# A change to a kernel

A Trainium2 kernel in Tile. Each change is traced through the code before it is run; then its result is given, and at the end why.

## The inputs

From the reference program:

~~~python
D_MODEL = 1024
BATCH = 1
SEQ = 512
DEPTH = 2
N_MIXERS = 2
N_RET = (DEPTH + 1) // 2
N_FOX = DEPTH // 2
D_PLE = 256
D_FF = 2816
EPS = 1e-6
RET_DK = 256
RET_HEADS = D_MODEL // RET_DK
RET_DV = 2 * RET_DK
RET_CHUNK = 128
ROPE_BASE = 10000.0
RET_IN = RET_HEADS * (2 * RET_DK + 2 * RET_DV)
FOX_DH = 64
FOX_HEADS = D_MODEL // FOX_DH
FOX_BLOCK = 128
FOX_IN = 3 * FOX_HEADS * FOX_DH + FOX_HEADS
kernel_name = "hybrid_retention_forgetting_attention_macaron"
_drawn_inputs = setup_inputs
def setup_inputs(seed: int = 0) -> dict:
    key = jax.random.key(seed)
    ks = jax.random.split(key, 14)
    f32 = jnp.float32
    nrm = lambda k, shape, fan: jax.random.normal(k, shape, f32) * (fan ** -0.5)
    return {
        "x": jax.random.normal(ks[0], (BATCH, SEQ, D_MODEL), f32),
        "p": jax.random.normal(ks[1], (DEPTH, BATCH, SEQ, D_PLE), f32),
        "norm_w": 1.0 + 0.02 * jax.random.normal(ks[2], (DEPTH, 4, D_MODEL), f32),
        "ffn_w_in": nrm(ks[3], (DEPTH, 2, D_MODEL, 2 * D_FF), D_MODEL),
        "ffn_w_out": nrm(ks[4], (DEPTH, 2, D_FF, D_MODEL), D_FF),
        "ret_w_in": nrm(ks[5], (N_RET, D_MODEL, RET_IN), D_MODEL),
        "ret_gn_w": 1.0 + 0.02 * jax.random.normal(ks[6], (N_RET, RET_HEADS, RET_DV), f32),
        "ret_w_out": nrm(ks[7], (N_RET, RET_HEADS * RET_DV, D_MODEL), RET_HEADS * RET_DV),
        "fox_w_in": nrm(ks[8], (N_FOX, D_MODEL, FOX_IN), D_MODEL),
        "fox_b_f": jax.random.uniform(ks[9], (N_FOX, FOX_HEADS), f32, 1.0, 4.0),
        "fox_w_out": nrm(ks[10], (N_FOX, D_MODEL, D_MODEL), D_MODEL),
        "ple_w_proj": nrm(ks[11], (DEPTH, D_PLE, D_MODEL), D_PLE),
        "ple_w_gate": nrm(ks[12], (DEPTH, D_MODEL, D_MODEL), D_MODEL),
        "final_norm_w": 1.0 + 0.02 * jax.random.normal(ks[13], (D_MODEL,), f32),
    }
def setup_inputs(seed=0):
    import zlib
    import numpy as np
    out = dict(_drawn_inputs(seed))
    spreads = {}
    factors = {}
    for name, (base, spread) in spreads.items():
        noise = np.random.default_rng([zlib.crc32(name.encode()), seed]).standard_normal(out[name].shape)
        drawn = base * np.exp(spread * noise) if base else spread * noise
        out[name] = __import__('jax').numpy.asarray(drawn.astype(out[name].dtype))
    for name, factor in factors.items():
        out[name] = (out[name] * factor).astype(out[name].dtype)
    return out
~~~

## The kernel

This version passes the check below. Parts that the changes do not touch are left out, as marked.

~~~python
import math
from contextlib import ExitStack
import numpy as np
import concourse.bass as bass
import concourse.tile as tile
from concourse import mybir
from concourse._compat import with_exitstack
from concourse.masks import make_identity
F32 = mybir.dt.float32
F32R = mybir.dt.float32r
AF = mybir.ActivationFunctionType
ALU = mybir.AluOpType
AX = mybir.AxisListType
P = 128
S = 512
D = 1024
KB = D // P
NT = S // P
DFF = 2816
NF = DFF // P
EPS = 1e-6
# ... lines 22 to 34 stand in the diff
            hi = self.split_pool.tile([P, 1024], F32R, name="whi")
# ... lines 36 to 45 stand in the diff
        self.used += 1
        return self.ready[self.used - 1]
@with_exitstack
def trunk(ctx, tc, a):
    nc = tc.nc
    ctx.enter_context(tc.manual_schedule(engines={mybir.EngineType.PE}))
    const = ctx.enter_context(tc.tile_pool(name="const", bufs=1))
    hpool = ctx.enter_context(tc.tile_pool(name="hpool", bufs=1))
    hnpool = ctx.enter_context(tc.tile_pool(name="hnpool", bufs=KB))
    wraw = ctx.enter_context(tc.tile_pool(name="wraw", bufs=3))
    wsplit = ctx.enter_context(tc.tile_pool(name="wsplit", bufs=LOOKAHEAD + 1))
    tmp = ctx.enter_context(tc.tile_pool(name="tmp", bufs=7))
    stat = ctx.enter_context(tc.tile_pool(name="stat", bufs=1))
    psum = ctx.enter_context(tc.tile_pool(name="psum", bufs=8, space=bass.MemoryType.PSUM))
    dram = ctx.enter_context(tc.tile_pool(name="dram", bufs=1, space=bass.MemoryType.DRAM))
    W = Weights(nc, wraw, wsplit)
    ffn_src = []
    for i in range(4):
        ins = [(a["ffn_w_in"][i, m], a["ffn_w_in"][i, NF + m]) for m in range(NF)]
        outs = [
            [a["ffn_w_out"][i, m][:, k0 * P : k1 * P] for k0, k1 in ((0, 8), (8, 16), (16, 22))]
            for m in range(KB)
        ]
        ffn_src.append((ins, outs))
    ret_qk = [[a["ret_qk"][c] for c in (2 * h, 2 * h + 1, 8 + 2 * h, 9 + 2 * h)] for h in range(RH)]
# ... lines 71 to 77 stand in the diff
    ple_p = [[a["ple_proj"][l, c] for c in range(2)] for l in range(2)]
    def plan_ffn(i):
        for g, u in ffn_src[i][0]:
            W.plan += [g, u]
        for cs in ffn_src[i][1]:
            W.plan += cs
    def plan_ple(l):
        for m in range(KB):
            if m % 4 == 0:
                W.plan.append(ple_p[l][m // 4])
            W.plan.append(ple_g[l][m])
# ... lines 89 to 135 stand in the diff
            nc.vector.tensor_tensor(out=lo, in0=src, in1=hi.bitcast(F32), op=ALU.subtract)
        else:
            nc.scalar.activation(hi, src, AF.Identity, scale=scale)
            nc.vector.scalar_tensor_tensor(
                out=lo, in0=src, scalar=scale, in1=hi.bitcast(F32), op0=ALU.mult, op1=ALU.subtract
            )
    def mm3(out, wh, wl, xh, xl, first, last):
# ... lines 143 to 171 stand in the diff
            for j in range(NT):
                nc.tensor.matmul(
                    total[:, 2 * j : 2 * j + 2], self.acc[:, j * P : (j + 1) * P], ones[:, 0:2],
                    start=True, stop=True,
                )
            self.c = stat.tile([P, NT], F32, name="cols")
            rsqrt(self.c, total[:, 0 : 2 * NT : 2], 1.0 / D, cols=True)
            return self.c
    def rsqrt(out, src, scale, cols=False):
        if cols:
            n = out.shape[1]
            v, t = (stat.tile([P, n], F32, name=x)[:, :] for x in ("cv", "ct"))
        else:
            v, t = temp(), temp()
        nc.vector.tensor_scalar(out=v, in0=src, scalar1=scale, scalar2=EPS, op0=ALU.mult, op1=ALU.add)
        nc.scalar.activation(t, v, AF.Sqrt)
        nc.vector.reciprocal(out, t)
        nc.vector.tensor_tensor(out=t, in0=out, in1=out, op=ALU.mult)
        nc.vector.tensor_tensor(out=t, in0=t, in1=v, op=ALU.mult)
        nc.vector.tensor_scalar(out=t, in0=t, scalar1=-0.5, scalar2=1.5, op0=ALU.mult, op1=ALU.add)
        nc.vector.tensor_tensor(out=out, in0=out, in1=t, op=ALU.mult)
    def proj(src, n):
        wh, wl = W.take(src)
        o = bank()
        for k in range(KB):
# ... lines 197 to 214 stand in the diff
                ahi.append(hi)
# ... lines 216 to 223 stand in the diff
                    finish(*held)
                held = (g, u)
            finish(*held)
            for m, cs in enumerate(outs):
                o = bank()
                k = 0
                for c in cs:
                    wh, wl = W.take(c)
                    for j in range(c.shape[1] // P):
# ... lines 233 to 242 stand in the diff
                o = bank()
# ... lines 244 to 250 stand in the diff
        os = [bank() for _ in range(NT)]
        for c in range(4):
            wh, wl = W.take(srcs[c])
            for j in range(2):
                k = 2 * c + j
                js = slice(j * S, (j + 1) * S)
                for t in range(NT):
                    ts_ = slice(t * P, (t + 1) * P)
# ... lines 259 to 263 left out
    def retention(n, nxt):
        with tc.tile_pool(name="ret", bufs=1, reuse_waits="tile") as pool:
            cs = pool.tile([P, S], F32, name="cos")
# ... lines 267 to 270 left out
            def rotate(x1, x2):
                out = []
                for s, (p, q, op) in enumerate(((cs, sn, ALU.subtract), (sn, cs, ALU.add))):
                    t1, t2 = temp(), temp()
                    nc.vector.tensor_tensor(out=t1, in0=x1, in1=p, op=ALU.mult)
                    nc.vector.tensor_tensor(out=t2, in0=x2, in1=q, op=ALU.mult)
                    nc.vector.tensor_tensor(out=t1, in0=t1, in1=t2, op=op)
                    hi = pool.tile([P, S], F32R, name="qkhi", bufs=4)
                    lo = pool.tile([P, S], F32R, name="qklo", bufs=4)
# ... lines 280 to 286 stand in the diff
                    nc.scalar.activation(sq, os[d], AF.Square)
                    if acc is None:
                        acc = sq
                    else:
# ... lines 291 to 298 stand in the diff
                rn = pool.tile([P, S], F32, name="rn")
                rsqrt(rn, r2, 1.0 / S)
                nc.vector.tensor_tensor(out=rn, in0=rn, in1=n.r, op=ALU.mult)
                return rn
            y = None
            for hd in range(RH):
                dk = pool.tile([P, S], F32, name="decay", bufs=2)
# ... lines 306 to 319 left out
                    hi = pool.tile([P, S], F32R, name="vhi", bufs=NT)
                    lo = pool.tile([P, S], F32R, name="vlo", bufs=NT)
# ... lines 322 to 324 left out
                for j in range(NT):
                    w = S - j * P
                    s = bank()
                    for b in range(2):
                        ks, qs = slice(j * P, (j + 1) * P), slice(j * P, S)
                        mm3(s[:, :w], kk[b][0][:, ks], kk[b][1][:, ks], q[b][0][:, qs], q[b][1][:, qs],
                            b == 0, b == 1)
                    t1 = temp()
                    nc.vector.scalar_tensor_tensor(
                        out=t1[:, :w], in0=s[:, :w], scalar=rk2[:, j : j + 1], in1=dk[:, :w],
                        op0=ALU.mult, op1=ALU.mult,
                    )
                    hi = pool.tile([P, w], F32R, name=f"uhi{j}")
# ... lines 338 to 379 stand in the diff
                    nc.vector.scalar_tensor_tensor(
                        out=t1, in0=os[d], scalar=gnw[:, 4 * hd + d : 4 * hd + d + 1], in1=rn,
# ... lines 382 to 541 stand in the diff
                t1 = temp()
                nc.sync.dma_start(out=t1, in_=pv[b])
                hi = pool.tile([P, S], F32R, name=f"phi{b}")
                lo = pool.tile([P, S], F32R, name=f"plo{b}")
# ... lines 546 to 577 stand in the diff
    ple(0, norms[3], norms[4])
# ... lines 579 to 593 stand in the diff
    ang = (np.arange(S, dtype=np.float32)[None, :] * inv[:, None]).astype(np.float32).astype(np.float64)
    rot = np.stack([np.cos(ang), np.sin(ang)]).astype(np.float32)
    lg = np.log1p(-np.exp2(-5.0 - np.arange(RH)))
    d = np.arange(S)[None, :] - np.arange(P)[:, None]
    decay = np.where(d[None] >= 0, np.exp(lg[:, None, None] * np.maximum(d, 0)[None]), 0.0) / 16.0
    return rot, decay.astype(np.float32)
def _layout(x, p, norm_w, ffn_w_in, ffn_w_out, ret_w_in, ret_gn_w, ret_w_out,
            fox_w_in, fox_b_f, fox_w_out, ple_w_proj, ple_w_gate, final_norm_w):
    c = np.ascontiguousarray
    def tiles(w):
# ... lines 604 to 611 left out
    small = np.concatenate(
# ... lines 613 to 618 left out
        axis=1,
    )
    wi, wo = ffn_w_in.reshape(4, D, 2 * DFF), ffn_w_out.reshape(4, DFF, D)
    rw, fx = ret_w_in[0], fox_w_in[0]
    rot, decay = _constants()
    return {
# ... lines 625 to 627 left out
        "rot": rot,
        "decay": decay,
        "ffn_w_in": np.stack([tiles(wi[i]) for i in range(4)]),
        "ffn_w_out": np.stack([tiles(wo[i]) for i in range(4)]),
        "ret_qk": c(tiles(rw[:, :2048])),
        "ret_v": c(wide(rw[:, 2048:4096])),
        "ret_g": c(tiles(rw[:, 4096:])),
# ... lines 635 to 641 stand in the diff
            [
                ple_w_proj[i].reshape(2, P, 2, 4, P).transpose(2, 1, 3, 0, 4).reshape(2, P, 1024)
                for i in range(2)
            ]
        ),
    }
def kernel(**inputs):
# ... lines 649 to 652 left out
    aps = {
        k: nc.dram_tensor(f"in_{k}", v.shape, mybir.dt.from_np(v.dtype), kind="ExternalInput").ap()
        for k, v in arrays.items()
    }
    aps["outT"] = nc.dram_tensor("outT", (D, S), F32, kind="ExternalOutput").ap()
# ... lines 658 to 661 left out
~~~

## The check

Each version is built for the chip and then run in the instruction-level simulator with its race detector on. The run must end, and the outputs must be finite and agree with the reference within bounds. A version can fail by a data race, a semaphore race, a deadlock, NaN or inf, wrong values, a read of memory that it has not written, or a refusal by the build. The simulator fills memory that was never written with NaN and refuses most reads of bytes that still belong to an earlier tile. Tile gives a tile its slot at its first write; tiles of one tag take their slots in the order in which the code first writes them, while other ready work may be reordered; a deadlock over slots is found when the kernel is built. The race detector takes semaphore waits and drains, with what follows from them, as order. Queue order serves between TensorE's matmuls and transposes, except in the row-tile case below; on another engine it does not order a compute instruction's write after an earlier compute instruction's read, whatever the distance. It also counts as data races, when nothing orders them, two engines on one PSUM bank and 32-partition quadrant, reads included; two matmuls from different row tiles of one tiling mode into one bank and quadrant; and two Pool instructions in which different Q7 cores both read or both write the same 16 partitions, the cores being counted from each operand's start partition. A wait on an engine's compute instruction covers its earlier compute instructions. Most reads of SBUF or PSUM bytes last written under another tensor's name are refused, padding included.

## Change 1, to the kernel above

~~~diff
--- before.py
+++ after.py
@@ -22,13 +22,16 @@
 RH = 4
 FH = 16
 LOOKAHEAD = 3
+KEPT = 6
 class Weights:
     def __init__(self, nc, raw_pool, split_pool):
         self.nc, self.raw_pool, self.split_pool = nc, raw_pool, split_pool
         self.plan, self.ready, self.used = [], [], 0
+        self.low = nc.vector
+        self.limit = None
     def emit(self, upto):
         nc = self.nc
-        while len(self.ready) < min(upto, len(self.plan)):
+        while len(self.ready) < min(upto, self.limit):
             src = self.plan[len(self.ready)]
             n = src.shape[1]
             raw = self.raw_pool.tile([P, 1024], F32, name="wraw")
@@ -36,10 +39,30 @@
             lo = self.split_pool.tile([P, 1024], F32R, name="wlo")
             nc.sync.dma_start(out=raw[:, :n], in_=src)
             nc.scalar.copy(hi[:, :n], raw[:, :n])
-            nc.vector.tensor_tensor(
+            self.low.tensor_tensor(
                 out=lo[:, :n], in0=raw[:, :n], in1=hi[:, :n].bitcast(F32), op=ALU.subtract
             )
             self.ready.append((hi, lo))
+    def emit_parts(self, count, width):
+        nc = self.nc
+        tiles = [
+            (
+                self.raw_pool.tile([P, 1024], F32, name="wraw"),
+                self.split_pool.tile([P, 1024], F32R, name="whi"),
+                self.split_pool.tile([P, 1024], F32R, name="wlo"),
+            )
+            for _ in range(count)
+        ]
+        for c in range(0, 1024, width):
+            cs = slice(c, c + width)
+            for src, (raw, hi, lo) in zip(self.plan, tiles):
+                nc.sync.dma_start(out=raw[:, cs], in_=src[:, cs])
+                nc.vector.tensor_copy(hi[:, cs], raw[:, cs])
+                nc.vector.tensor_tensor(
+                    out=lo[:, cs], in0=raw[:, cs], in1=hi[:, cs].bitcast(F32), op=ALU.subtract
+                )
+            yield
+        self.ready += [(hi, lo) for _, hi, lo in tiles]
     def take(self, src):
         assert self.plan[self.used] is src
         self.emit(self.used + 1 + LOOKAHEAD)
@@ -71,7 +94,7 @@
     ret_v = [[a["ret_v"][h][:, c * 1024 : (c + 1) * 1024] for c in range(4)] for h in range(RH)]
     ret_g = [[a["ret_g"][4 * h + c] for c in range(4)] for h in range(RH)]
     ret_o = [[a["ret_o"][h, c] for c in range(4)] for h in range(RH)]
-    fox_qk = [[a["fox_qk"][p], a["fox_qk"][8 + p]] for p in range(8)]
+    fox_qk = [[a["fox_qk"][8 + p], a["fox_qk"][p]] for p in range(8)]
     fox_v = [[a["fox_v"][h][:, c * 1024 : (c + 1) * 1024] for c in range(4)] for h in range(2)]
     fox_o = [[a["fox_o"][h, c] for c in range(4)] for h in range(2)]
     ple_g = [[a["ple_gate"][l, m] for m in range(KB)] for l in range(2)]
@@ -89,47 +112,43 @@
     plan_ffn(0)
     for h in range(RH):
         W.plan += ret_qk[h] + ret_v[h]
-        if h == 0:
-            W.plan += ret_g[0]
-        else:
-            W.plan += ret_o[h - 1] + ret_g[h]
-    W.plan += ret_o[RH - 1]
+        if 0 < h < RH - 1:
+            W.plan += ret_o[h - 1]
+        W.plan += ret_g[h]
+    W.plan += ret_o[RH - 2] + ret_o[RH - 1]
     plan_ffn(1)
     plan_ple(0)
     plan_ffn(2)
-    W.plan += fox_v[0] + fox_qk[0]
+    W.plan.append(a["fox_f"])
+    W.plan += fox_v[0]
     for p in range(8):
-        if p < 7:
-            W.plan += fox_qk[p + 1]
-        else:
-            W.plan += fox_o[0]
-        if p == 4:
+        W.plan += fox_qk[p]
+        if p == 5:
             W.plan += fox_v[1]
-    W.plan += fox_o[1]
+    W.plan += fox_o[0] + fox_o[1]
     plan_ffn(3)
     plan_ple(1)
+    W.limit = len(W.plan) - KEPT
     h = [hpool.tile([P, S], F32, name=f"h{b}") for b in range(KB)]
     small = const.tile([P, 89], F32, name="small")
-    nc.sync.dma_start(out=small, in_=a["small"])
+    nc.scalar.dma_start(out=small, in_=a["small"])
     nw = lambda n: small[:, n * 8 : n * 8 + 8]
     fw = small[:, 64:72]
     gnw = small[:, 72:88]
     bf = small[0:FH, 88:89]
     xv = a["xT"].rearrange("(b p) t -> b p t", p=P)
-    for b in range(2):
-        nc.sync.dma_start(out=h[b], in_=xv[b])
-    W.emit(1)
-    for b in range(2, 5):
-        nc.sync.dma_start(out=h[b], in_=xv[b])
-    W.emit(2)
-    for b in range(5, KB):
-        nc.sync.dma_start(out=h[b], in_=xv[b])
+    for b in range(KB):
+        nc.scalar.dma_start(out=h[b], in_=xv[b])
     ones = const.tile([P, P], F32, name="ones")
     nc.vector.memset(ones, 1.0)
+    ones_r = const.tile([P, P], F32R, name="ones_r")
+    nc.vector.memset(ones_r.bitcast(F32), 1.0)
+    ident = const.tile([P, P], F32, name="ident")
+    make_identity(nc, ident)
     def bank():
         return psum.tile([P, S], F32, name="bank")
-    def temp():
-        return tmp.tile([P, S], F32, name="tmp")
+    def temp(dtype=F32):
+        return tmp.tile([P, S], dtype, name="tmp")
     def split(src, hi, lo, scale=None):
         if scale is None:
             nc.scalar.copy(hi, src)
@@ -143,29 +162,37 @@
         nc.tensor.matmul(out, wh, xh, start=first, stop=False)
         nc.tensor.matmul(out, wh, xl, start=False, stop=False)
         nc.tensor.matmul(out, wl, xh, start=False, stop=last)
+    def over_features(acc):
+        hi, lo = temp(F32R), temp(F32R)
+        split(acc, hi, lo)
+        total = bank()
+        nc.tensor.matmul(total, ones_r, hi, start=True, stop=False)
+        nc.tensor.matmul(total, ones_r, lo, start=False, stop=True)
+        return total
     class Norm:
-        def __init__(self, gain, split_it=True):
-            self.gain, self.split_it = gain, split_it
-            self.hi, self.lo, self.acc = [], [], None
+        def __init__(self, gain):
+            self.gain, self.hi, self.lo, self.acc = gain, [], [], None
+        def halves(self, b):
+            hi = hnpool.tile([P, S], F32R, name="hnhi")
+            lo = hnpool.tile([P, S], F32R, name="hnlo")
+            split(h[b], hi, lo, self.gain[:, b : b + 1])
+            self.hi.append(hi)
+            self.lo.append(lo)
+        def square(self, b, ts_=slice(0, S)):
+            if self.acc is None:
+                self.acc = stat.tile([P, S], F32, name="acc")
+            if b == 0:
+                nc.scalar.activation(self.acc[:, ts_], h[b][:, ts_], AF.Square)
+            else:
+                sq = temp()[:, ts_]
+                nc.scalar.activation(sq, h[b][:, ts_], AF.Square)
+                nc.gpsimd.tensor_tensor(out=self.acc[:, ts_], in0=self.acc[:, ts_], in1=sq, op=ALU.add)
         def block(self, b):
-            if self.split_it:
-                hi = hnpool.tile([P, S], F32R, name="hnhi")
-                lo = hnpool.tile([P, S], F32R, name="hnlo")
-                split(h[b], hi, lo, self.gain[:, b : b + 1])
-                self.hi.append(hi)
-                self.lo.append(lo)
-            if b == 0:
-                self.acc = stat.tile([P, S], F32, name="acc")
-                nc.scalar.activation(self.acc, h[b], AF.Square)
-            else:
-                sq = temp()
-                nc.scalar.activation(sq, h[b], AF.Square)
-                nc.gpsimd.tensor_tensor(out=self.acc, in0=self.acc, in1=sq, op=ALU.add)
+            self.halves(b)
+            self.square(b)
         def rows(self):
             self.r = stat.tile([P, S], F32, name="rows")
-            total = bank()
-            nc.tensor.matmul(total, ones, self.acc, start=True, stop=True)
-            rsqrt(self.r, total, 1.0 / D)
+            rsqrt(self.r, over_features(self.acc), 1.0 / D)
             return self.r
         def columns(self):
             total = bank()
@@ -197,18 +224,15 @@
             ks = slice(k * P, (k + 1) * P)
             mm3(o, wh[:, ks], wl[:, ks], n.hi[k], n.lo[k], k == 0, k == KB - 1)
         return o
-    def residual(b, o, scale):
-        nc.vector.scalar_tensor_tensor(out=h[b], in0=o, scalar=scale, in1=h[b], op0=ALU.mult, op1=ALU.add)
     def ffn(i, n, nxt):
         ins, outs = ffn_src[i]
         with tc.tile_pool(name=f"ffn{i}", bufs=NF, reuse_waits="tile") as pool:
             ahi, alo = [], []
             def finish(g, u):
-                tg, tu, sg = temp(), temp(), temp()
-                nc.vector.tensor_tensor(out=tg, in0=g, in1=n.r, op=ALU.mult)
-                nc.scalar.activation(sg, tg, AF.Silu)
-                nc.vector.tensor_tensor(out=tu, in0=u, in1=n.r, op=ALU.mult)
-                nc.vector.tensor_tensor(out=sg, in0=sg, in1=tu, op=ALU.mult)
+                sg = temp()
+                nc.vector.tensor_tensor(out=sg, in0=g, in1=n.r, op=ALU.mult)
+                nc.scalar.activation(sg, sg, AF.Silu)
+                nc.vector.tensor_tensor(out=sg, in0=u, in1=sg, op=ALU.mult)
                 hi = pool.tile([P, S], F32R, name="ahi")
                 lo = pool.tile([P, S], F32R, name="alo")
                 split(sg, hi, lo)
@@ -216,8 +240,16 @@
                 alo.append(lo)
             held = None
             for m, (gs, us) in enumerate(ins):
-                g = proj(gs, n)
-                u = proj(us, n)
+                if i == 0 and m == 0:
+                    (gh, gl), (uh, ul) = W.take(gs), W.take(us)
+                    g, u = bank(), bank()
+                    for k in range(KB):
+                        ks = slice(k * P, (k + 1) * P)
+                        mm3(g, gh[:, ks], gl[:, ks], n.hi[k], n.lo[k], k == 0, k == KB - 1)
+                        mm3(u, uh[:, ks], ul[:, ks], n.hi[k], n.lo[k], k == 0, k == KB - 1)
+                else:
+                    g = proj(gs, n)
+                    u = proj(us, n)
                 if m == 0:
                     n.rows()
                 else:
@@ -233,10 +265,14 @@
                         js = slice(j * P, (j + 1) * P)
                         mm3(o, wh[:, js], wl[:, js], ahi[k], alo[k], k == 0, k == NF - 1)
                         k += 1
-                residual(m, o, 0.5)
+                t1 = temp()
+                nc.vector.scalar_tensor_tensor(
+                    out=t1, in0=o, scalar=0.5, in1=n.r, op0=ALU.mult, op1=ALU.mult
+                )
+                nc.vector.tensor_tensor(out=h[m], in0=h[m], in1=t1, op=ALU.add)
                 nxt.block(m)
-    def out_part(srcs, yhi, ylo, nxt):
-        for c in range(4):
+    def out_part(srcs, yhi, ylo, nxt, chunks=range(4)):
+        for c in chunks:
             wh, wl = W.take(srcs[c])
             for j in range(2):
                 m = 2 * c + j
@@ -244,7 +280,7 @@
                 for k in range(4):
                     ks = slice((4 * j + k) * P, (4 * j + k + 1) * P)
                     mm3(o, wh[:, ks], wl[:, ks], yhi[k], ylo[k], k == 0, k == 3)
-                residual(m, o, 1.0)
+                nc.vector.tensor_tensor(out=h[m], in0=o, in1=h[m], op=ALU.add)
                 if nxt is not None:
                     nxt.block(m)
     def v_part(srcs, n):
@@ -280,7 +316,7 @@
                     split(t1, hi, lo)
                     out.append((hi, lo))
                 return out
-            def normed(os, hd):
+            def squares(os):
                 acc = None
                 for d in range(4):
                     sq = temp()
@@ -291,8 +327,7 @@
                         nc.gpsimd.tensor_tensor(out=acc, in0=acc, in1=sq, op=ALU.add)
                 return acc
             def head_scale(acc):
-                total = bank()
-                nc.tensor.matmul(total, ones, acc, start=True, stop=True)
+                total = over_features(acc)
                 r2 = temp()
                 nc.vector.tensor_tensor(out=r2, in0=total, in1=n.r, op=ALU.mult)
                 nc.vector.tensor_tensor(out=r2, in0=r2, in1=n.r, op=ALU.mult)
@@ -338,42 +373,34 @@
                     lo = pool.tile([P, w], F32R, name=f"ulo{j}")
                     split(t1[:, :w], hi, lo)
                     u.append((hi, lo))
-                def gates():
-                    sg = []
-                    for c in range(4):
-                        g = proj(ret_g[hd][c], n)
-                        if c == 1 and hd > 0:
-                            yield None
-                        t1 = temp()
-                        nc.vector.tensor_tensor(out=t1, in0=g, in1=n.r, op=ALU.mult)
-                        s_ = pool.tile([P, S], F32, name="sg", bufs=4)
-                        nc.scalar.activation(s_, t1, AF.Silu)
-                        sg.append(s_)
-                    yield sg
-                def pv():
-                    os = []
-                    for d in range(4):
-                        o = bank()
-                        ds_ = slice(d * P, (d + 1) * P)
-                        for j in range(NT):
-                            mm3(o[:, j * P : S], v[j][0][:, ds_], v[j][1][:, ds_], u[j][0], u[j][1],
-                                j == 0, j == NT - 1)
-                        os.append(o)
-                    return os
-                if hd == 0:
-                    (sg,) = gates()
-                    os = pv()
-                    acc = normed(os, hd)
-                    pending = (os, acc, sg)
-                    rn = head_scale(acc)
-                else:
+                sg = []
+                def gate(c):
+                    g = proj(ret_g[hd][c], n)
+                    t1 = temp()
+                    nc.vector.tensor_tensor(out=t1, in0=g, in1=n.r, op=ALU.mult)
+                    s_ = pool.tile([P, S], F32, name="sg", bufs=4)
+                    nc.scalar.activation(s_, t1, AF.Silu)
+                    sg.append(s_)
+                early = 0 if 0 < hd < RH - 1 else 2
+                if not early:
                     out_part(ret_o[hd - 1], y[0], y[1], None)
-                    os = pv()
-                    acc = normed(os, hd)
-                    it = gates()
-                    next(it)
-                    rn = head_scale(acc)
-                    sg = next(it)
+                for c in range(early):
+                    gate(c)
+                os = []
+                for d in range(4):
+                    o = bank()
+                    ds_ = slice(d * P, (d + 1) * P)
+                    for j in range(NT):
+                        mm3(o[:, j * P : S], v[j][0][:, ds_], v[j][1][:, ds_], u[j][0], u[j][1],
+                            j == 0, j == NT - 1)
+                    os.append(o)
+                acc = squares(os)
+                gate(early)
+                rn = head_scale(acc)
+                for c in range(early + 1, 4):
+                    gate(c)
+                if hd == RH - 1:
+                    out_part(ret_o[hd - 1], y[0], y[1], None)
                 y = ([], [])
                 for d in range(4):
                     t1 = temp()
@@ -382,160 +409,199 @@
                         op0=ALU.mult, op1=ALU.mult,
                     )
                     nc.vector.tensor_tensor(out=t1, in0=t1, in1=sg[d], op=ALU.mult)
-                    hi = pool.tile([P, S], F32R, name="yhi", bufs=4)
-                    lo = pool.tile([P, S], F32R, name="ylo", bufs=4)
+                    hi = pool.tile([P, S], F32R, name="yhi", bufs=8)
+                    lo = pool.tile([P, S], F32R, name="ylo", bufs=8)
                     split(t1, hi, lo)
                     y[0].append(hi)
                     y[1].append(lo)
             out_part(ret_o[RH - 1], y[0], y[1], nxt)
     def forgetting(n, nxt):
+        H = 64
         with tc.tile_pool(name="fox", bufs=1, reuse_waits="tile") as pool:
-            ident = pool.tile([P, P], F32, name="ident")
-            make_identity(nc, ident)
-            rq8 = pool.tile([P, NT], F32, name="rq8")
             cdram = dram.tile([FH, S], F32, name="cdram")
-            fraw = temp()[:, : KB * FH]
-            nc.sync.dma_start(out=fraw, in_=a["fox_f"])
-            fhi = wsplit.tile([P, 1024], F32R, name="whi")
-            flo = wsplit.tile([P, 1024], F32R, name="wlo")
-            nc.vector.memset(fhi.bitcast(F32), 0.0)
-            nc.vector.memset(flo.bitcast(F32), 0.0)
-            v3 = lambda t: t.rearrange("p (k c) -> p k c", k=KB)[:, :, 0:FH]
-            f3 = fraw.rearrange("p (k c) -> p k c", k=KB)
-            nc.scalar.copy(v3(fhi), f3)
-            nc.vector.tensor_tensor(out=v3(flo), in0=f3, in1=v3(fhi).bitcast(F32), op=ALU.subtract)
-            fz = bank()
-            for k in range(KB):
-                ks = slice(k * P, (k + 1) * P)
-                mm3(fz, fhi[:, ks], flo[:, ks], n.hi[k], n.lo[k], k == 0, k == KB - 1)
-            def cumulative():
-                z, e, u_, l = (temp()[0:FH] for _ in range(4))
-                nc.vector.tensor_tensor(out=z, in0=fz[0:FH], in1=n.r[0:FH], op=ALU.mult)
-                nc.scalar.activation(e, z, AF.Abs, bias=bf)
-                nc.scalar.activation(e, e, AF.Exp, scale=-1.0)
-                nc.vector.tensor_scalar(out=u_, in0=e, scalar1=1.0, scalar2=None, op0=ALU.add)
-                nc.scalar.activation(l, u_, AF.Ln)
-                t_ = temp()[0:FH]
-                nc.vector.tensor_scalar(out=t_, in0=u_, scalar1=-1.0, scalar2=None, op0=ALU.add)
-                nc.vector.tensor_tensor(out=e, in0=e, in1=t_, op=ALU.subtract)
-                nc.vector.reciprocal(u_, u_)
-                nc.vector.tensor_tensor(out=e, in0=e, in1=u_, op=ALU.mult)
-                nc.vector.tensor_tensor(out=l, in0=l, in1=e, op=ALU.add)
-                nc.vector.tensor_scalar(out=z, in0=z, scalar1=bf, scalar2=0.0, op0=ALU.add, op1=ALU.min)
-                c0 = pool.tile([FH, S], F32, name="c0")
-                c1 = pool.tile([FH, S], F32, name="c1")
-                nc.vector.tensor_tensor(out=c0, in0=z, in1=l, op=ALU.subtract)
-                cur, new = c0, c1
-                d = 1
-                while d < S:
-                    nc.scalar.copy(new[:, 0:d], cur[:, 0:d])
-                    nc.vector.tensor_tensor(out=new[:, d:S], in0=cur[:, d:S], in1=cur[:, 0 : S - d], op=ALU.add)
-                    cur, new = new, cur
-                    d *= 2
-                nc.sync.dma_start(out=cdram, in_=cur)
+            W.low = nc.gpsimd
+            fz = proj(a["fox_f"], n)
+            n.rows()
+            n.columns()
+            z, e, u_, l, t_ = (temp()[0:FH] for _ in range(5))
+            nc.vector.tensor_tensor(out=z, in0=fz[0:FH], in1=n.r[0:FH], op=ALU.mult)
+            nc.scalar.activation(e, z, AF.Abs, bias=bf)
+            nc.scalar.activation(e, e, AF.Exp, scale=-1.0)
+            nc.vector.tensor_scalar(out=u_, in0=e, scalar1=1.0, scalar2=None, op0=ALU.add)
+            nc.scalar.activation(l, u_, AF.Ln)
+            nc.vector.tensor_scalar(out=t_, in0=u_, scalar1=-1.0, scalar2=None, op0=ALU.add)
+            nc.vector.tensor_tensor(out=e, in0=e, in1=t_, op=ALU.subtract)
+            nc.vector.reciprocal(u_, u_)
+            nc.vector.tensor_tensor(out=e, in0=e, in1=u_, op=ALU.mult)
+            nc.vector.tensor_tensor(out=l, in0=l, in1=e, op=ALU.add)
+            nc.vector.tensor_scalar(out=z, in0=z, scalar1=bf, scalar2=0.0, op0=ALU.add, op1=ALU.min)
+            cur, new = temp()[0:FH], temp()[0:FH]
+            nc.vector.tensor_tensor(out=cur, in0=z, in1=l, op=ALU.subtract)
+            d = 1
+            while d < S:
+                nc.scalar.copy(new[:, 0:d], cur[:, 0:d])
+                nc.vector.tensor_tensor(out=new[:, d:S], in0=cur[:, d:S], in1=cur[:, 0 : S - d], op=ALU.add)
+                cur, new = new, cur
+                d *= 2
+            nc.sync.dma_start(out=cdram, in_=cur)
             def v_block(half):
                 vs = v_part(fox_v[half], n)
-                if half == 0:
-                    n.rows()
-                    n.columns()
-                    nc.vector.tensor_scalar(out=rq8, in0=n.c, scalar1=0.125, scalar2=None, op0=ALU.mult)
-                    cumulative()
-                v = []
+                out = []
                 for t in range(NT):
-                    hi = pool.tile([P, S], F32R, name="vhi", bufs=NT)
-                    lo = pool.tile([P, S], F32R, name="vlo", bufs=NT)
-                    split(vs[t], hi, lo, n.c[:, t : t + 1])
-                    v.append((hi, lo))
-                return v
-            def qk(p):
+                    vt = pool.tile([P, 8, 2, H], F32R, name="vt", bufs=NT)
+                    split(vs[t].rearrange("p (h d) -> p h d", h=8), vt[:, :, 0, :], vt[:, :, 1, :], n.c[:, t : t + 1])
+                    out.append(vt)
+                return out
+            own = [slice(0, H), slice(H, P)]
+            def k_part(p):
                 o = proj(fox_qk[p][0], n)
-                qhi = pool.tile([P, S], F32R, name="qhi")
-                qlo = pool.tile([P, S], F32R, name="qlo")
-                split(o, qhi, qlo)
+                t1 = temp()
+                nc.vector.tensor_tensor(out=t1, in0=o, in1=n.r, op=ALU.mult)
+                klo = pool.tile([P, S], F32R, name="klo")
+                khi = []
+                for e in range(2):
+                    kh = pool.tile([P, S], F32R, name=f"khi{e}")
+                    nc.scalar.copy(kh[own[e]], t1[own[e]])
+                    nc.scalar.copy(kh[own[1 - e]], t1[own[e]])
+                    nc.vector.tensor_tensor(
+                        out=klo[own[e]], in0=t1[own[e]], in1=kh[own[e]].bitcast(F32), op=ALU.subtract
+                    )
+                    khi.append(kh)
+                return khi, klo
+            def q_part(p):
                 o = proj(fox_qk[p][1], n)
                 t1 = temp()
-                nc.vector.tensor_tensor(out=t1, in0=o, in1=n.r, op=ALU.mult)
-                khi = pool.tile([P, S], F32R, name="khi")
-                klo = pool.tile([P, S], F32R, name="klo")
-                split(t1, khi, klo)
-                return qhi, qlo, khi, klo
-            def scores(p, e, x):
-                qhi, qlo, khi, klo = x
-                rows = slice(64 * e, 64 * e + 64)
-                cb = pool.tile([P, S], F32, name="cb", bufs=3)
-                nc.sync.dma_start(out=cb, in_=cdram[2 * p + e : 2 * p + e + 1, :].to_broadcast([P, S]))
-                st = pool.tile([P, 3 * NT], F32, name=f"sm{e}")
+                nc.vector.scalar_tensor_tensor(
+                    out=t1, in0=o, scalar=H ** -0.5, in1=n.r, op0=ALU.mult, op1=ALU.mult
+                )
+                out = []
+                for e in range(2):
+                    q = pool.tile([P, S], F32R, name=f"q{e}")
+                    nc.scalar.copy(q[own[e]], t1[own[e]])
+                    nc.vector.tensor_tensor(
+                        out=q[own[1 - e]], in0=t1[own[e]], in1=q[own[e]].bitcast(F32), op=ALU.subtract
+                    )
+                    out.append(q)
+                return out
+            def scores(p, q, k):
+                khi, klo = k
+                shared = bank()
                 ps = []
-                for i in range(NT):
-                    w = (i + 1) * P
-                    qs = slice(i * P, (i + 1) * P)
-                    s = bank()
-                    mm3(s[:, :w], qhi[rows, qs], qlo[rows, qs], khi[rows, :w], klo[rows, :w], True, True)
-                    t1 = pool.tile([P, w], F32, name=f"p{e}{i}")
-                    nc.vector.scalar_tensor_tensor(
-                        out=t1, in0=s[:, :w], scalar=rq8[:, i : i + 1], in1=cb[:, :w],
-                        op0=ALU.mult, op1=ALU.subtract,
+                for e in range(2):
+                    cb = pool.tile([P, S], F32, name="cb", bufs=2)
+                    cm = pool.tile([P, S], F32, name="cm", bufs=2)
+                    nc.sync.dma_start(out=cb, in_=cdram[2 * p + e : 2 * p + e + 1, :].to_broadcast([P, S]))
+                    nc.gpsimd.affine_select(
+                        out=cm.rearrange("p (i k) -> p i k", i=NT), in_=cb.rearrange("p (i k) -> p i k", i=NT),
+                        compare_op=ALU.is_ge, fill=3.0e38, base=0, pattern=[[0, NT], [-1, P]],
+                        channel_multiplier=1,
                     )
-                    dg = t1[:, i * P : w]
-                    nc.gpsimd.affine_select(
-                        out=dg, in_=dg, compare_op=ALU.is_ge, fill=-3.0e38, base=0,
-                        pattern=[[-1, P]], channel_multiplier=1,
-                    )
-                    nc.vector.tensor_reduce(out=st[:, i : i + 1], in_=t1, axis=AX.X, op=ALU.max, negate=True)
-                    nc.scalar.activation(
-                        t1, t1, AF.Exp, bias=st[:, i : i + 1], accum_out=st[:, NT + i : NT + i + 1]
-                    )
-                    nc.vector.reciprocal(st[:, 2 * NT + i : 2 * NT + i + 1], st[:, NT + i : NT + i + 1])
-                    nc.vector.tensor_scalar(
-                        out=t1, in0=t1, scalar1=st[:, 2 * NT + i : 2 * NT + i + 1], scalar2=None, op0=ALU.mult
-                    )
-                    ps.append(t1)
+                    st = pool.tile([P, 5 * NT], F32, name=f"sm{e}")
+                    two, one = bank(), bank()
+                    where = {
+                        0: two[:, 0:P], 1: shared[:, 2 * P * e : 2 * P * (e + 1)], 2: two[:, P:S], 3: one
+                    }
+                    for i in (0, 2, 1, 3):
+                        w = (i + 1) * P
+                        qs = slice(i * P, w)
+                        nc.tensor.matmul(where[i], q[e][:, qs], khi[e][:, :w], start=True, stop=False)
+                        nc.tensor.matmul(where[i], q[e][own[e], qs], klo[own[e], :w], start=False, stop=True)
+                    mine = [None] * NT
+                    for i in (0, 2, 1, 3):
+                        w, b = (i + 1) * P, i * P
+                        col = lambda c: st[:, c * NT + i : c * NT + i + 1]
+                        t1 = pool.tile([P, w], F32, name=f"p{e}{i}")
+                        s = where[i]
+                        if i > 0:
+                            nc.vector.tensor_tensor_reduce(
+                                out=t1[:, :b], in0=s[:, :b], in1=cb[:, :b], scale=1.0, scalar=-3.0e38,
+                                op0=ALU.subtract, op1=ALU.max, accum_out=col(0),
+                            )
+                        nc.vector.tensor_tensor_reduce(
+                            out=t1[:, b:], in0=s[:, b:], in1=cm[:, b:w], scale=1.0,
+                            scalar=col(0) if i > 0 else -3.0e38,
+                            op0=ALU.subtract, op1=ALU.max, accum_out=col(1),
+                        )
+                        nc.vector.tensor_scalar(out=col(2), in0=col(1), scalar1=-1.0, scalar2=None, op0=ALU.mult)
+                        nc.scalar.activation(t1, t1, AF.Exp, bias=col(2), accum_out=col(3))
+                        nc.vector.reciprocal(col(4), col(3))
+                        nc.vector.tensor_scalar(out=t1, in0=t1, scalar1=col(4), scalar2=None, op0=ALU.mult)
+                        mine[i] = t1
+                    ps.append(mine)
                 return ps
             def turn(e, ps):
-                out = []
+                at = {0: 0, 1: S, 3: S + 3 * P, 2: 2 * S}
+                hi = pool.tile([P, 10 * P], F32R, name=f"thi{e}")
+                lo = pool.tile([P, 10 * P], F32R, name=f"tlo{e}")
+                for js in ((0,), (1, 3), (2,)):
+                    o = bank()
+                    c = 0
+                    for j in js:
+                        for i in range(j, NT):
+                            nc.tensor.transpose(o[:, c : c + P], ps[i][:, j * P : (j + 1) * P], ident)
+                            c += P
+                    ts_ = slice(at[js[0]], at[js[0]] + c)
+                    split(o[:, :c], hi[:, ts_], lo[:, ts_])
+                return [(hi[:, at[j] : at[j] + S - j * P], lo[:, at[j] : at[j] + S - j * P]) for j in range(NT)]
+            def attend(p, e, v, pt, y):
+                o = bank()
+                hd = 2 * (p % 4) + e
                 for j in range(NT):
-                    w = S - j * P
-                    o = bank()
-                    for i in range(j, NT):
-                        nc.tensor.transpose(
-                            o[:, (i - j) * P : (i - j + 1) * P], ps[i][:, j * P : (j + 1) * P], ident
-                        )
-                    hi = pool.tile([P, w], F32R, name=f"thi{e}{j}")
-                    lo = pool.tile([P, w], F32R, name=f"tlo{e}{j}")
-                    split(o[:, :w], hi, lo)
-                    out.append((hi, lo))
-                return out
+                    vt = v[j][:, hd, :, :].rearrange("p a d -> p (a d)")
+                    nc.tensor.matmul(o[:, j * P : S], vt, pt[j][0], start=j == 0, stop=False)
+                    nc.tensor.matmul(o[:, j * P : S], vt, pt[j][1], start=False, stop=j == NT - 1)
+                t1 = temp()
+                nc.scalar.copy(t1[0:H], o[H:P])
+                nc.vector.tensor_tensor(out=y[own[e]], in0=o[0:H], in1=t1[0:H], op=ALU.add)
             yhi, ylo = [], []
-            def attend(p, v, pts):
-                cols = slice((p % 4) * P, (p % 4 + 1) * P)
-                hi = pool.tile([P, S], F32R, name="ohi", bufs=8)
-                lo = pool.tile([P, S], F32R, name="olo", bufs=8)
-                for e in range(2):
-                    o = bank()
-                    for j in range(NT):
-                        mm3(o[:, j * P : S], v[j][0][:, cols], v[j][1][:, cols], pts[e][j][0], pts[e][j][1],
-                            j == 0, j == NT - 1)
-                    rows = slice(64 * e, 64 * e + 64)
-                    split(o[rows], hi[rows], lo[rows])
+            def split_y(y):
+                hi = pool.tile([P, S], F32R, name="ohi", bufs=7)
+                lo = pool.tile([P, S], F32R, name="olo", bufs=7)
+                split(y, hi, lo)
                 yhi.append(hi)
                 ylo.append(lo)
             v = v_block(0)
-            x = qk(0)
-            sm = [scores(0, e, x) for e in range(2)]
+            k = k_part(0)
+            q = q_part(0)
+            sm = scores(0, q, k)
+            old = None
             for p in range(8):
-                if p < 7:
-                    x = qk(p + 1)
+                y = temp() if old else None
+                last = p == 7
+                if last:
+                    out_part(fox_o[0], yhi[0:4], ylo[0:4], None, range(1))
                 else:
-                    out_part(fox_o[0], yhi[0:4], ylo[0:4], None)
+                    k = k_part(p + 1)
+                if old:
+                    attend(p - 1, 0, v, old[0], y)
+                new = [turn(0, sm[0])]
+                if last:
+                    out_part(fox_o[0], yhi[0:4], ylo[0:4], None, range(1, 2))
+                else:
+                    q = q_part(p + 1)
+                if old:
+                    attend(p - 1, 1, v, old[1], y)
+                    split_y(y)
                 if p == 4:
                     v = v_block(1)
-                pts = [turn(e, sm[e]) for e in range(2)]
-                if p < 7:
-                    sm = [scores(p + 1, e, x) for e in range(2)]
-                attend(p, v, pts)
+                new.append(turn(1, sm[1]))
+                if not last:
+                    sm = scores(p + 1, q, k)
+                old = new
+            out_part(fox_o[0], yhi[0:4], ylo[0:4], None, range(2, 4))
+            y = temp()
+            for e in range(2):
+                attend(7, e, v, old[e], y)
+            split_y(y)
+            W.low = nc.vector
             out_part(fox_o[1], yhi[4:8], ylo[4:8], nxt)
-    def ple(l, n, nxt):
-        with tc.tile_pool(name=f"ple{l}", bufs=1, reuse_waits="tile") as pool:
+    def ple(l, n, nxt, parts=1):
+        w = S // parts
+        with ExitStack() as pools:
+            pool = pools.enter_context(tc.tile_pool(name=f"ple{l}", bufs=1, reuse_waits="tile"))
+            if parts > 1:
+                W.split_pool = pools.enter_context(tc.tile_pool(name="wkept", bufs=KEPT, reuse_waits="tile"))
+                W.limit = len(W.plan)
             phi, plo = [], []
             pv = a["pT"][l].rearrange("(b p) t -> b p t", p=P)
             for b in range(2):
@@ -546,32 +612,81 @@
                 split(t1, hi, lo)
                 phi.append(hi)
                 plo.append(lo)
-            wp = None
-            def finish(m, g, o):
-                t1, t2 = temp(), temp()
-                nc.vector.tensor_tensor(out=t1, in0=g, in1=n.r, op=ALU.mult)
-                nc.scalar.activation(t1, t1, AF.Sigmoid)
-                nc.vector.tensor_tensor(out=t2, in0=o, in1=t1, op=ALU.mult)
-                nc.vector.tensor_tensor(out=h[m], in0=h[m], in1=t2, op=ALU.add)
-                nxt.block(m)
-            held = None
-            for m in range(KB):
-                if m % 4 == 0:
-                    wp = W.take(ple_p[l][m // 4])
-                g = proj(ple_g[l][m], n)
-                o = bank()
-                for k in range(2):
-                    ks = slice(((m % 4) * 2 + k) * P, ((m % 4) * 2 + k + 1) * P)
-                    mm3(o, wp[0][:, ks], wp[1][:, ks], phi[k], plo[k], k == 0, k == 1)
-                if m == 0:
-                    n.rows()
-                else:
-                    finish(*held)
-                held = (m, g, o)
-            finish(*held)
-    norms = [Norm(nw(i)) for i in range(8)] + [Norm(fw, split_it=False)]
+            ws = {}
+            def weights(src):
+                if id(src) not in ws:
+                    ws[id(src)] = W.take(src)
+                return ws[id(src)]
+            for part in range(parts):
+                ts_ = slice(part * w, (part + 1) * w)
+                def finish(m, g, o):
+                    t1, t2 = temp()[:, :w], temp()[:, :w]
+                    nc.vector.tensor_tensor(out=t1, in0=g, in1=n.r[:, ts_], op=ALU.mult)
+                    nc.scalar.activation(t1, t1, AF.Sigmoid)
+                    nc.vector.tensor_tensor(out=t2, in0=o, in1=t1, op=ALU.mult)
+                    nc.vector.tensor_tensor(out=h[m][:, ts_], in0=h[m][:, ts_], in1=t2, op=ALU.add)
+                    if parts == 1:
+                        nxt.block(m)
+                    else:
+                        nxt.square(m, ts_)
+                held = None
+                for m in range(KB):
+                    wp = weights(ple_p[l][m // 4])
+                    wh, wl = weights(ple_g[l][m])
+                    both = bank() if parts > 1 else None
+                    g = both[:, :w] if parts > 1 else bank()
+                    for k in range(KB):
+                        ks = slice(k * P, (k + 1) * P)
+                        mm3(g, wh[:, ks], wl[:, ks], n.hi[k][:, ts_], n.lo[k][:, ts_], k == 0, k == KB - 1)
+                    o = both[:, w:] if parts > 1 else bank()
+                    for k in range(2):
+                        ks = slice(((m % 4) * 2 + k) * P, ((m % 4) * 2 + k + 1) * P)
+                        mm3(o, wp[0][:, ks], wp[1][:, ks], phi[k][:, ts_], plo[k][:, ts_], k == 0, k == 1)
+                    if m == 0 and part == 0:
+                        n.rows()
+                    if held:
+                        finish(*held)
+                    if m == 1 and part > 0:
+                        store(nxt, slice(ts_.start - w, ts_.start))
+                    held = (m, g, o)
+                finish(*held)
+            if parts > 1:
+                store(nxt, ts_)
+    def store(n, ts_):
+        w = ts_.stop - ts_.start
+        nb = w // P
+        total = bank()
+        for j in range(nb):
+            nc.tensor.matmul(
+                total[:, 2 * j : 2 * j + 2], n.acc[:, ts_.start + j * P : ts_.start + (j + 1) * P], ones[:, 0:2],
+                start=True, stop=True,
+            )
+        r = stat.tile([P, nb], F32, name="last")
+        rsqrt(r, total[:, 0 : 2 * nb : 2], 1.0 / D, cols=True)
+        diag = temp()[:, :w]
+        nc.vector.tensor_tensor(
+            out=diag.rearrange("p (j t) -> p j t", j=nb), in0=ident.unsqueeze(1).to_broadcast([P, nb, P]),
+            in1=r.unsqueeze(2).to_broadcast([P, nb, P]), op=ALU.mult,
+        )
+        rows = bank()
+        nc.tensor.matmul(rows[:, :w], ones, diag, start=True, stop=True)
+        ov = a["outT"].rearrange("(b p) t -> b p t", p=P)
+        for b in range(KB):
+            o = temp()[:, :w]
+            nc.vector.scalar_tensor_tensor(
+                out=o, in0=h[b][:, ts_], scalar=fw[:, b : b + 1], in1=rows[:, :w], op0=ALU.mult, op1=ALU.mult
+            )
+            nc.sync.dma_start(out=ov[b][:, ts_], in_=o)
+    norms = [Norm(nw(i)) for i in range(8)] + [Norm(fw)]
+    first = W.emit_parts(2, 2 * P)
     for b in range(KB):
-        norms[0].block(b)
+        if b % 2 == 0:
+            next(first)
+        norms[0].halves(b)
+    for _ in first:
+        pass
+    for b in range(KB):
+        norms[0].square(b)
     ffn(0, norms[0], norms[1])
     retention(norms[1], norms[2])
     ffn(1, norms[2], norms[3])
@@ -579,15 +694,7 @@
     ffn(2, norms[4], norms[5])
     forgetting(norms[5], norms[6])
     ffn(3, norms[6], norms[7])
-    ple(1, norms[7], norms[8])
-    r = norms[8].rows()
-    ov = a["outT"].rearrange("(b p) t -> b p t", p=P)
-    for b in range(KB):
-        o = temp()
-        nc.vector.scalar_tensor_tensor(
-            out=o, in0=h[b], scalar=fw[:, b : b + 1], in1=r, op0=ALU.mult, op1=ALU.mult
-        )
-        nc.sync.dma_start(out=ov[b], in_=o)
+    ple(1, norms[7], norms[8], parts=2)
 def _constants():
     half = 128
     inv = (np.float32(10000.0) ** (-np.arange(half, dtype=np.float32) / np.float32(half))).astype(np.float32)
@@ -635,7 +742,7 @@
         "ret_o": c(outp(ret_w_out[0])),
         "fox_qk": c(tiles(fx[:, :2048])),
         "fox_v": c(wide(fx[:, 2048:3072])),
-        "fox_f": c(fx[:, 3072:].reshape(KB, P, FH).transpose(1, 0, 2).reshape(P, KB * FH)),
+        "fox_f": c(np.tile(fx[:, 3072:], 8).reshape(KB, P, P).transpose(1, 0, 2).reshape(P, KB * P)),
         "fox_o": c(outp(fox_w_out[0])),
         "ple_gate": np.stack([tiles(ple_w_gate[i]) for i in range(2)]),
         "ple_proj": np.stack(
~~~

### Trace

1. Hunks in order.
- `Weights`: `KEPT = 6`, `self.low`, `self.limit`; `emit_parts` fills two weight tiles in 256-column parts (tags wraw, whi, wlo).
- `fox_qk` order swapped to k, q; plan reordered, `fox_f` becomes a planned weight.
- x and `small` load on the ScalarE queue; `ones_r`, `ident` in `const`.
- `over_features`: two tmp tiles as F32R, one bank.
- `Norm` split into `halves` and `square`.
- `ffn`: one `n.r` factor moved behind the output matmul.
- `retention`: gate order, `yhi`/`ylo` bufs 4 to 8.
- `forgetting`: rewritten; tags vt, klo, khi0/1, q0/1, cb, cm, thi, tlo, ohi/olo (bufs 7); banks `shared`, `two`, `one`.
- `ple` with `parts=2`, pool `wkept`, new `store`.
- `_layout`: `fox_f` tiled to 1024 columns.

2. Does the plan match the takes? Retention: hd 0 has `early = 2`, takes qk, v, gates 0 to 3. hd 1 and 2 take `ret_o[hd-1]` before the gates. hd 3 takes gates, `ret_o[2]`, `ret_o[3]`. Forgetting takes `fox_f`, `fox_v[0]`, k0, q0, then trip p takes k(p+1), q(p+1); trip 4 takes `fox_v[1]` after pair 5, as `if p == 5` plans. Trip 7 takes chunks 0 and 1 of `fox_o[0]`, the tail chunks 2, 3. The sequences agree with `assert self.plan[self.used] is src`.

3. `wkept`: ple 1 has ten entries: p0, g0 to g3, p1, g4 to g7. `W.limit = len(W.plan) - KEPT` lets p0, g0, g1, g2 into the four wsplit slots; the last ffn take emits three of them ahead, beside the tile in use. The other six go to `wkept` with `bufs=KEPT`. All ten live through both parts: 4 + 6 slots. `emit_parts` uses two of three wraw slots, and `self.ready` grows when `for _ in first` exhausts the generator, before the first take.

4. `ffn` arithmetic: silu(g·r)·u, summed over features, times 0.5·r. r is per token, so per column, and commutes with the contraction. `nxt.block(m)` writes tag `acc`, not `rows`, so `n.r` stays valid. The hn slots are freed after the input projections. Values are unchanged.

5. Space in the fox pool per partition: vt 4 × 4 KiB = 16; klo, khi0/1, q0/1 10; cb, cm 8; p tiles 2 × 5 = 10; thi/tlo 4 × 5 = 20; ohi/olo 28. Total about 92 KiB. Outer pools: h 16, hn 32, wraw 12, wsplit 32, tmp 14, stat about 4.2, const about 1.9: about 112. The sum is 204 KiB against about 208, so bytes follow. Outer: 16384 + 32768 + 12288 + 32768 + 14336 + 4096 = 112640, plus const 356 + 1536 and small stat tiles under 256: about 114800. Fox: 94208 + 2 × 80 = 94368. Together about 209200 of about 212,800; it fits. Retention grows by 16 KiB; its declarations are partly left out, so no total forms.

6. Slots in the fox loop. `thi0` has one slot: trip p runs `attend(p - 1, 0, ...)` before `turn(0, sm[0])`, and likewise for e = 1. `v = v_block(1)` comes after both attends of pair 3. `ohi` with 7 slots: pairs 0 to 6 fill them; pair 7 needs slot 0, freed by `out_part(..., range(2, 4))`, which precedes it. The tmp tile `y` is created first but written in `attend`, after `k_part`'s `t1`; live temps stay below seven. No cycle appears on these tags.

7. PSUM in `scores`: `shared` holds i = 1 for both heads, columns 0:256 and 256:512; `two` holds i = 0 in 0:128 and i = 2 in 128:512. Each group is two consecutive matmuls, `start=True` then `start=False`. The next group's start clears bits, not data, and the earlier group is complete. Five banks of eight are live. Sums are right.

8. Row tiles in `scores`: the second matmul reads `q[e][own[e], qs]` and `klo[own[e], :w]`, 64 rows; e = 0 uses rows 0:64, e = 1 rows 64:128. Both write `shared`, all four quadrants. Is that pair ordered? The code order is: e = 0 matmuls, e = 0 VectorE reads of `shared[:, 0:256]`, then e = 1 writes of `shared[:, 256:512]`. A same-bank pair of two engines in one tensor is serialized: the read waits on the e = 0 write, the e = 1 write waits on the read. That semaphore chain orders the two row tiles. `two` and `one` are fresh per head.

9. Operand partitions in `k_part`: `nc.scalar.copy(kh[own[1 - e]], t1[own[e]])` has one input and starts at 0 or 64. `klo[own[e]]` takes both inputs from `own[e]`. In `q_part` both inputs start at `own[e]`, only the output moves. All 128 partitions of `kh`, `klo`, `q` are written. The products give qhi·khi + qlo·khi + qhi·klo. In `attend`, `o[0:H]` is PSUM and `t1[0:H]` SBUF, one PSUM input; rows 0:64 hold vhi·p, rows 64:128 vlo·p. ScalarE's read of `o[H:P]` precedes the add through `t1`.

10. Mask: `pattern=[[0, NT], [-1, P]]` keeps p − k ≥ 0 in every block and fills 3e38, so s − 3e38 is finite and exp gives 0. The running max goes `col(0)` to `col(1)`. `cb` is written by DMA before `affine_select`, whose operands all start at partition 0. The Trainium skill does not say how `tensor_tensor_reduce` takes its operands; `scalar=col(0)` is fp32 SBUF and `s` is the only PSUM input.

11. GpSimd `self.low` reads `raw` and `hi` in SBUF only, partition 0 start; legal. It writes an F32R tile. `ones_r` is written through `bitcast(F32)` and then read as an F32R matmul operand; the Trainium skill does not say whether a writer must round to float32r. The bytes are written under the name `ones_r`, and 1.0 is exact.

12. `turn`: banks hold 512, 384 + 128, 256 columns; `at` gives 0, 512, 896, 1024, ending at 1280 = 10·P. Every column returned is written.

13. `ple` parts and `store`: `both[:, :w]` completes before `both[:, w:]` starts. `square` writes `acc[:, 0:256]` at part 0, m = 0 and `acc[:, 256:512]` at part 1. Tag `acc` has one slot, whose earlier tile is freed by `n.rows()` at m = 0, before the first `finish`. `store` for part 0 runs at part 1, m = 1, after `finish(*held)` of m = 7. `ones` times `diag` spreads r[token] over partitions; `diag` is fully written. `cv`, `ct` change size under one tag only.

14. Weighing: no certain fault appears. The riskiest access is the e = 1 row-tile write into `shared`, closed by the preceding `tensor_tensor_reduce` reads of `s = where[i]` at i = 1. Build refusals of the new operand forms and retention space remain possible. The forecast is a pass.

Verdict before the run: it passes the check (chance of passing: 62 in 100).

### Result

The version deadlocked.

~~~text
DeadlockException: Deadlock detected!
Tile whi_15853 (needed by I-15856, InstTensorCopy from kernel.py::41) is waiting for a slot of tag 'whi' (without tag= or offset=, a tile's tag is its name) of pool 'wkept' (bufs=6); all of that tag's slots are held by whi_15650, whi_15656, whi_15710, whi_15755, whi_15801, whi_15847.
If the tiles on a line above must be live at the same time, raise bufs= for their tag or give some of them another tag.
  line 765, in kernel: with tile.TileContext(nc) as tc:
~~~

## Trying a fix

The message wants a seventh `whi` in pool `wkept`, whose six slots are all held. With L = len(W.plan), ple 1 plans entries L-10 to L-1. The last take of `ffn(3, ...)` asks for `emit(L - 7)`, so `wsplit` gets only p0, g0, g1. `ple` then replaces `W.split_pool`, and its first take asks for L-6 entries: g2 is drawn from `wkept`, followed by g3, p1, g4, g5, g6 and g7. That is seven. `ws` keeps them all for part 1, so none is freed. The assignment of `W.split_pool` set this off. The repair here is to emit g2 into the fourth `wsplit` slot before the switch; the last ffn weight's reads stand earlier in the code and free that slot. This keeps the split 4 + 6 that `KEPT` intends.

~~~diff
--- before.py
+++ after.py
@@ -601,4 +601,5 @@
             pool = pools.enter_context(tc.tile_pool(name=f"ple{l}", bufs=1, reuse_waits="tile"))
             if parts > 1:
+                W.emit(W.limit)
                 W.split_pool = pools.enter_context(tc.tile_pool(name="wkept", bufs=KEPT, reuse_waits="tile"))
                 W.limit = len(W.plan)
~~~

At the inserted call `W.limit` is L-6, so exactly g2 is emitted into `wsplit`, whose oldest tile has no later reader. The first take in `ple` then emits nothing, and six entries fill `wkept`. No slot is added, so space is unchanged. Plan order is unchanged too. The remaining risk is a fault behind the build stop, such as a race in `scores` or wrong values from the new reductions; the steps checked make that less likely than a pass. Chance of passing: 83 in 100.

The patched version passed the check.

The run confirms that the slot fault at the pool switch is gone and that nothing behind it fails the check; the patched version was not run on a chip. The patch cures the fault and gives up no part of the change. It only makes g2's writes wait for the last ffn weight's reads. Setting `KEPT = 7` would by count also fit, as 3 + 7, with 8 KiB more per partition; no run tested it.

## Why change 1 failed

The deciding rule is Tile's: tiles of one tag are first written in code order, and a slot frees only after its tile's last use. g2's last reads are in part 1, m = 2. Those matmuls stand behind part 0's m = 7 matmuls, which need g7, so the wait closes on itself. The earlier kernel had no `wkept` and used each weight in one pass.

On a chip. The build stops while the instructions are being ordered, so no program exists and nothing reaches a chip.

The trace in hindsight. Step 3 went wrong. It wrote that the limit "lets p0, g0, g1, g2 into the four wsplit slots; the last ffn take emits three of them ahead", then "The other six go to `wkept`". Three emitted out of ten leaves seven, and this disagreement with `KEPT = 6` was not resolved.

The step took `W.limit` as a count that is reached, though `min(upto, self.limit)` makes it only a cap. It never asked which call emits g2, or which pool is current at that call. The printed code answers both: no `take` or `emit` stands between the last ffn take and the assignment to `W.split_pool`.

Step 14's "no certain fault appears" is false as a result. It named the row tiles in `scores` as the riskiest access, but the ordering that step 8 gives for them holds, and the patched version passed with those lines unchanged.

To carry over. When a change switches the pool of a look-ahead prefetcher partway through its plan, compute the index actually emitted at the switch, not the cap. Compare the number of entries left with the new pool's `bufs` wherever they all stay live together.
